# A change to a kernel

A Trainium2 kernel in Tile. Each change is traced through the code before it is run; then its result is given, and at the end why.

## The inputs

From the reference program:

~~~python
D_MODEL = 1024
BATCH = 1
SEQ = 512
DEPTH = 2
GRID_W = 64
CTX_LEN = 256
HEAD_DIM = 64
ATTN_DIM = D_MODEL // 2
N_Q_HEADS = ATTN_DIM // HEAD_DIM
N_KV_HEADS = N_Q_HEADS // 4
Q_PER_KV = N_Q_HEADS // N_KV_HEADS
KV_DIM = N_KV_HEADS * HEAD_DIM
GMLP_DIM = D_MODEL - ATTN_DIM
GMLP_GROUP_DIM = 128
N_GMLP_GROUPS = GMLP_DIM // GMLP_GROUP_DIM
CHUNK = 128
MIX_DIM = ATTN_DIM + GMLP_DIM
IN_DIM = ATTN_DIM + 2 * KV_DIM + 2 * GMLP_DIM
FF_DIM = 4 * D_MODEL
Q_BLOCK = 128
ROPE_THETA = 10000.0
EPS = 1e-6
N_MOD = 6
kernel_name = "hybrid_gmlp_gqa_prefix_dit"
_drawn_inputs = setup_inputs
def setup_inputs(seed: int = 0) -> dict:
    key = jax.random.key(seed)
    ks = jax.random.split(key, 17)
    f32 = jnp.float32
    nrm = lambda k, shape, s: (jax.random.normal(k, shape, f32) * s)
    gain = lambda k, shape: 1.0 + 0.02 * jax.random.normal(k, shape, f32)
    return {
        "x": nrm(ks[0], (BATCH, SEQ, D_MODEL), 1.0),
        "c": nrm(ks[1], (BATCH, D_MODEL), 1.0),
        "ctx": nrm(ks[2], (BATCH, CTX_LEN, D_MODEL), 1.0),
        "c_ctx": nrm(ks[3], (D_MODEL,), 1.0),
        "w_mod": nrm(ks[4], (DEPTH, D_MODEL, N_MOD * D_MODEL), D_MODEL ** -0.5),
        "b_mod": nrm(ks[5], (DEPTH, N_MOD * D_MODEL), 0.02),
        "norm1_g": gain(ks[6], (DEPTH, D_MODEL)),
        "w_in": nrm(ks[7], (DEPTH, D_MODEL, IN_DIM), D_MODEL ** -0.5),
        "q_norm_g": gain(ks[8], (DEPTH, HEAD_DIM)),
        "k_norm_g": gain(ks[9], (DEPTH, HEAD_DIM)),
        "gmlp_norm_g": gain(ks[10], (DEPTH, GMLP_DIM)),
        "w_spatial": nrm(ks[11], (DEPTH, N_GMLP_GROUPS, CHUNK, CHUNK), CHUNK ** -0.5),
        "b_spatial": gain(ks[12], (DEPTH, N_GMLP_GROUPS, CHUNK)),
        "w_out": nrm(ks[13], (DEPTH, MIX_DIM, D_MODEL), MIX_DIM ** -0.5),
        "norm2_g": gain(ks[14], (DEPTH, D_MODEL)),
        "w_ff1": nrm(ks[15], (DEPTH, D_MODEL, FF_DIM), D_MODEL ** -0.5),
        "w_ff2": nrm(ks[16], (DEPTH, FF_DIM, D_MODEL), FF_DIM ** -0.5),
    }
def setup_inputs(seed=0):
    import zlib
    import numpy as np
    out = dict(_drawn_inputs(seed))
    spreads = {}
    factors = {'ctx': 3.367,
     'norm1_g': 4.145,
     'q_norm_g': 8.0,
     'k_norm_g': 8.0,
     'gmlp_norm_g': 7.095,
     'b_spatial': 7.271,
     'norm2_g': 2.863}
    for name, (base, spread) in spreads.items():
        noise = np.random.default_rng([zlib.crc32(name.encode()), seed]).standard_normal(out[name].shape)
        drawn = base * np.exp(spread * noise) if base else spread * noise
        out[name] = __import__('jax').numpy.asarray(drawn.astype(out[name].dtype))
    for name, factor in factors.items():
        out[name] = (out[name] * factor).astype(out[name].dtype)
    return out
~~~

## The kernel

This version passes the check below. Parts that the changes do not touch are left out, as marked.

~~~python
from contextlib import ExitStack, nullcontext
import numpy as np
import concourse.bass as bass
import concourse.tile as tile
from concourse import mybir
from concourse._compat import with_exitstack
F32 = mybir.dt.float32
F32R = mybir.dt.float32r
I32 = mybir.dt.int32
AF = mybir.ActivationFunctionType
ALU = mybir.AluOpType
AX = mybir.AxisListType
D = 1024
KT = 8
SEQ = 512
CTX = 256
T = SEQ + CTX
DEPTH = 2
HD = 64
EPS = 1e-6
GELU_A = 0.044715
GELU_S = GELU_A * float(np.sqrt(2.0 / np.pi))
PK1 = {"c": (0, 8), "cc": (8, 16), "bmod": (16, 112), "ng": (112, 144), "gn": (144, 152), "ident": (152, 280), "sel": (280, 312)}
PK2 = {"qg": (0, 64), "kg": (64, 128), "bs": (128, 640)}
LATE = (3, None)
PAR = {"KF": 1, "XO": 1, "MS": 3, "KB": 6, "S0": 200.0, "S2": 1.0, "BK": 1, "CS": 0, "S1": 2400.0, "NS": 2, "CX": 0,
       "FM0": 'DA', "FM1": '', "FC": 7, "MP": [0, 1], "YC": [0, 1], "YK": [0], "RM": {}, "WP": ['out1', 'out0'],
# ... lines 28 to 34 stand in the diff
    return lambda: left.pop()() if left else None
class Flow:
    def __init__(self):
        self.vt = 0.0
        self.todo = []
        self.n = 0
        self.fillers = []
        self.busy = False
    def defer(self, delay, fn):
        self.n += 1
        self.todo.append((self.vt + delay, self.n, fn))
        self.todo.sort(key=lambda e: e[:2])
    def tick(self, ns=0.0):
        self.vt += ns
        if self.busy:
            return
        self.busy = True
        while self.todo and self.todo[0][0] <= self.vt:
            self.todo.pop(0)[2]()
        self.busy = False
    def fill(self, until):
        while self.vt < until:
# ... lines 57 to 66 left out
            self.tick()
    def fill0(self, until):
        while self.vt < until:
            self.vt = max(self.vt, min([until] + [e[0] for e in self.todo]))
            self.tick()
    def step(self):
        while self.fillers:
            try:
                if next(self.fillers[0]) != "wait":
                    break
                return
            except StopIteration:
                self.fillers.pop(0)
        self.tick()
    def drain(self):
        while self.todo:
            self.fill(self.todo[0][0] + 1e-6)
    def run_fillers(self):
        while self.fillers:
# ... lines 86 to 97 stand in the diff
        else:
            o += tok(l, 0)
# ... lines 100 to 108 stand in the diff
            o += mod(4) + mod(5)
            rest = mod(6) + mod(7) + mod(8) + mod(9) + mod(10) + mod(11)
            n = 0
            for c in FILL0:
                if c == "m":
                    o.append(rest.pop(0))
                elif c == "o":
                    if n % 4 == 0:
                        o.append(("out", 0, 0, n // 4))
# ... lines 118 to 123 left out
        for ch in range(8):
            if ch < 7:
                o.append(("ff1", l, ch * 4 + 4))
# ... lines 127 to 131 left out
def trunk(ctx: ExitStack, tc: tile.TileContext, xT, pk1, pk2, rope, wsT, w_mod, w_tok, w_u, w_out, w_ff1, w_ff2, outT):
    nc = tc.nc
    vec, act, pe, pool_e = nc.vector, nc.scalar, nc.tensor, nc.gpsimd
    fl = Flow()
    const = ctx.enter_context(tc.tile_pool(name="const", bufs=1))
    units = ctx.enter_context(tc.tile_pool(name="units", bufs=1))
    ring = ctx.enter_context(tc.tile_pool(name="ring", bufs=1))
    tmp = ctx.enter_context(tc.tile_pool(name="tmp", bufs=1))
    psum = ctx.enter_context(tc.tile_pool(name="psum", bufs=1, space=bass.MemoryType.PSUM))
    seq = [0]
    def nm(s):
        seq[0] += 1
        return f"{s}_{seq[0]}"
    def unit(tag, shape, dt=F32R):
        return units.tile(shape, dt, tag=tag, name=nm(tag))
    def tw(shape, dt=F32):
        return tmp.tile(shape, dt, tag="w", name=nm("w"), bufs=3)
    def tsm(shape, dt=F32):
        return tmp.tile(shape, dt, tag="s", name=nm("s"), bufs=3)
    def tk(shape, dt=F32R):
        return tmp.tile(shape, dt, tag="k", name=nm("k"), bufs=1)
    def small(n, dt=F32, tag="m", bufs=9):
        return tmp.tile([128, n], dt, tag=tag, name=nm(tag), bufs=bufs)
    def pa():
        return psum.tile([128, 1024], F32, tag="a", name=nm("pa"), bufs=2)
    def pb(shape=(128, 512)):
        return psum.tile(list(shape), F32, tag="b", name=nm("pb"), bufs=2)
    def pt(shape=(128, 512)):
        return psum.tile(list(shape), F32, tag="t", name=nm("pt"), bufs=2)
    def mm(out, a, b, start, stop, n):
        pe.matmul(out, a, b, start=start, stop=stop)
        fl.vt += max(n / 2.4, 113.0) + 3.0
    def split(hi, lo, src, eng=None):
        act.copy(hi, src)
        (eng or vec).tensor_tensor(out=lo, in0=src, in1=hi.bitcast(F32), op=ALU.subtract)
    order = block_order()
# ... lines 168 to 180 stand in the diff
                    nc.sync.dma_start(X[i][:, :, SEQ:T], xT[i][:, :, SEQ:T])
                state["pos"] += 1
                continue
            src = dram[key[0]]
            for i in key[1:]:
                src = src[i]
            early = EARLY[state["pos"]] if state["pos"] < len(EARLY) else None
            if early:
                raw = unit(early, [128, 1024], F32)
            elif key[0] == "mod":
                two = [ring.tile([128, 1024], F32, tag=t, name=nm(t), bufs=RING) for t in ("hi", "lo")]
                for i in range(2):
                    nc.sync.dma_start(two[i], w_mod[0, key[2], key[3] + i])
                ready.append((key, *two))
                state["pos"] += 1
                state["live"] += 1
                continue
            else:
                raw = ring.tile([128, 1024], F32, tag="raw", name=nm("raw"), bufs=2)
            nc.sync.dma_start(raw, src)
            if key[0] == "mod":
                ready.append((key, raw, None))
                state["pos"] += 1
                continue
            hi = ring.tile([128, 1024], F32R, tag="hi", name=nm("hi"), bufs=RING)
            lo = ring.tile([128, 1024], F32R, tag="lo", name=nm("lo"), bufs=RING)
# ... lines 207 to 217 left out
    def take(*key):
        if not ready:
            settle()
        k, hi, lo = ready.pop(0)
        assert k == key, (k, key)
        return hi, lo
    def release(n=1):
        state["freed"] += n
        fl.defer(PAR["REL"], settle)
# ... lines 227 to 235 left out
        vec.tensor_tensor(out=t, in0=y, in1=y, op=ALU.mult)
        vec.scalar_tensor_tensor(out=t, in0=t, scalar=-0.703952253, in1=v, op0=ALU.mult, op1=ALU.mult)
        vec.scalar_tensor_tensor(out=y, in0=t, scalar=1.681914091, in1=y, op0=ALU.add, op1=ALU.mult)
        vec.tensor_tensor(out=t, in0=y, in1=y, op=ALU.mult)
        vec.tensor_tensor(out=r, in0=t, in1=v, op=ALU.mult)
        vec.tensor_scalar(t, r, 0.375, -1.25, op0=ALU.mult, op1=ALU.add)
        vec.tensor_tensor(out=t, in0=t, in1=r, op=ALU.mult)
        vec.scalar_tensor_tensor(out=y, in0=t, scalar=1.875, in1=y, op0=ALU.add, op1=ALU.mult)
# ... lines 244 to 246 left out
    P1 = lambda k: c1[:, PK1[k][0]:PK1[k][1]]
    ident = P1("ident")
    ones = const.tile([128, 128], F32, name="ones")
# ... lines 250 to 252 left out
    X = [unit(f"X{i}", [128, 2, T], F32) for i in range(4)]
# ... lines 254 to 259 left out
    vec.scalar_tensor_tensor(out=sc, in0=sc, scalar=1.0, in1=cin, op0=ALU.add, op1=ALU.mult)
# ... lines 261 to 265 left out
    def mod_chunk(l, j, lag=1200.0):
        ps = pb()
        ns = PAR["NS"] if j < 4 else 4
        rows = ns * 32
        for kb in range(0, 4, ns // 2):
# ... lines 271 to 292 left out
    def mod_wide(l):
        raw = tk([128, 2, 512], F32)
# ... lines 295 to 299 left out
        for j in range(12):
            conds = range(2 if j < 4 else 1)
            acc = unit("C1", [128, 2, 512], F32)
# ... lines 303 to 334 left out
    def mod_store(l, j, src, nc_=2):
        b0 = PK1["bmod"][0] + l * 48 + j * 4
        vec.tensor_tensor(out=modT[l][:, j * 4:j * 4 + 4, 0:nc_], in0=src, in1=c1[:, b0:b0 + 4].unsqueeze(2).broadcast_to([128, 4, nc_]), op=ALU.add)
        if j // 2 in (1, 4):
            w, k0 = (0 if j // 2 == 1 else 1), (j % 2) * 4
            g0 = PK1["ng"][0] + (l * 2 + w) * 8 + k0
            vec.scalar_tensor_tensor(out=Amod[l][w][:, k0:k0 + 4, 0:nc_], in0=modT[l][:, j * 4:j * 4 + 4, 0:nc_], scalar=1.0,
                                     in1=c1[:, g0:g0 + 4].unsqueeze(2).broadcast_to([128, 4, nc_]), op0=ALU.add, op1=ALU.mult)
    cx = kv0 = None
    ET = mybir.EngineType
    EN = {"D": ET.DVE, "P": ET.PE, "A": ET.Activation, "G": ET.Pool}
# ... lines 346 to 348 left out
    def run(gen):
        for _ in gen:
            fl.tick()
    class Norm:
        def __init__(self, l, w, off, n, cond):
            self.l, self.w, self.off, self.n, self.cond = l, w, off, n, cond
            self.acc = None
            self.tagn = 1 << (2 * l + w)
        def step(self, k):
            off, n = self.off, self.n
            if k == 0:
                tg = "acc0" if off == 0 else "acc1"
                self.acc = tmp.tile([128, n], F32, tag=tg, name=nm(tg), bufs=1)
                act.activation(self.acc, xk(0)[:, off:off + n], AF.Square)
                return
            sq = (tw if self is cx and PAR['SQ'] else tsm)([128, n])
# ... lines 365 to 377 stand in the diff
            r = rsqrt(v, o, self.l)
            o = 0
            for a in every:
                a.diag(r[:, o:o + a.n // 128])
                o += a.n // 128
        def diag(self, r):
            nt = self.n // 128
# ... lines 385 to 390 left out
        def apply(self, h, ks=range(KT), between=None):
            l, w, off, n, cond = self.l, self.w, self.off, self.n, self.cond
            B = lambda k: modT[l][:, w * 24 + k, cond:cond + 1]
            def low(k, t):
                (pool_e if k % 2 < PAR['LP'].get('%d%d%d' % (l, w, off // 256), 0) else vec).scalar_tensor_tensor(out=h[k][:, 1, off:off + n], in0=t, scalar=B(k), in1=h[k][:, 0, off:off + n].bitcast(F32), op0=ALU.add, op1=ALU.subtract)
            last = None
            for k in ks:
                t = tsm([128, n])
                vec.scalar_tensor_tensor(out=t, in0=xk(k)[:, off:off + n], scalar=Amod[l][w][:, k, cond:cond + 1], in1=self.bc[:, 0:n], op0=ALU.mult, op1=ALU.mult)
                act.activation(h[k][:, 0, off:off + n], t, AF.Identity, bias=B(k))
# ... lines 401 to 406 left out
        def finish_later(self, h, d1=None):
            def one():
                self.sums()
                fl.defer(d1 or PAR["N1%d%d" % (self.l, self.w)], two)
            def two():
                self.bcast()
                self.apply(h)
            fl.defer(PAR["N0%d%d" % (self.l, self.w)], one)
# ... lines 415 to 421 stand in the diff
            if k // 4 not in self.wb:
                self.wb[k // 4] = take(*self.key, k // 4)
            hi, lo = self.wb[k // 4]
            c = slice((k % 4) * 256, (k % 4 + 1) * 256)
            hk = self.h[k]
            return lambda ts: ((hk[:, 0, ts], hi[:, c]), (hk[:, 0, ts], lo[:, c]), (hk[:, 1, ts], hi[:, c]))
        def bank(self, tp):
            ps = (pt if self.early else pb)((128, 2, 256))
            self.left -= 1
            for t in range(2):
                ts = slice((tp * 2 + t) * 128, (tp * 2 + t + 1) * 128)
                for k in range(KT):
                    for i, (a, b) in enumerate(self.passes(k)(ts)):
                        mm(ps[:, t, :], a, b, k == 0 and i == 0, k == KT - 1 and i == 2, 256)
                    if k % 4 == 3:
                        if self.left == 0 and t == 1:
                            release()
                        fl.tick()
            self.sink(tp, ps)
            fl.tick()
        def wide(self, ks=range(KT)):
            if 0 in ks:
                self.left -= 2
                self.ps = [pa().rearrange("p (t n) -> p t n", t=2) for _ in range(2)]
            for k in ks:
                for t in range(4):
                    ts = slice(t * 128, t * 128 + 128)
                    for i, (a, b) in enumerate(self.passes(k)(ts)):
                        mm(self.ps[t // 2][:, t % 2, 0:256], a, b, k == 0 and i == 0, k == KT - 1 and i == 2, 256)
                fl.tick()
# ... lines 452 to 457 stand in the diff
        for whi, wlo, rhi, rlo in pairs:
            for a, b in ((whi, rhi), (whi, rlo), (wlo, rhi)):
                mm(dst, a, b[:, off:off + n], i == 0, i == tot - 1, n)
                i += 1
    def w8(wb, R):
        whi, wlo = wb
        return [(whi[:, k * 128:k * 128 + 128], wlo[:, k * 128:k * 128 + 128], R[k][:, 0, :], R[k][:, 1, :]) for k in range(KT)]
    def w4(wb, m, R):
        whi, wlo = wb
        o = (m % 2) * 128
        return [(whi[:, k * 256 + o:k * 256 + o + 128], wlo[:, k * 256 + o:k * 256 + o + 128], R[k][:, 0, :], R[k][:, 1, :]) for k in range(4)]
    def consts(l):
        k2 = const.tile([128, 640], F32, tag="k2", name=nm("k2"))
        nc.scalar.dma_start(k2, pk2[l])
        P2 = lambda k: k2[:, PK2[k][0]:PK2[k][1]]
        cs = tw([128, 2, 4, 32])
        nc.scalar.dma_start(cs, rope)
        G = const.tile([128, 2, 2, 4, 64], F32, tag="G", name=nm("G"))
# ... lines 476 to 482 left out
        wr = ring.tile([128, 512], F32, tag="raw", name=nm("raw"), bufs=2)
# ... lines 484 to 491 left out
    def layer(l, h, nxt, K, kv=None, kv0=0):
        last = l == DEPTH - 1
        TQ = SEQ if last else T
        NP = TQ // 256
        dense = DENSE[l]
        nd, dn = len(dense), dense[0][1]
        P2, G, ws, gnh = K
# ... lines 499 to 501 left out
        Q = []
        def qk(ps4, tp, nh, which):
            sq = tsm([128, 2, nh, 64])
            act.activation(sq, ps4, AF.Square)
            ss = small(2 * nh)
            vec.tensor_reduce(out=ss.rearrange("p (a b) -> p a b", b=nh), in_=sq, axis=AX.X, op=ALU.add)
            t1 = tw([128, 2, nh, 64])
            if tp < 2:
                bcast = lambda a: a.unsqueeze(2).broadcast_to([128, 2, nh, a.shape[-1]])
                vec.tensor_tensor(out=t1, in0=ps4, in1=bcast(G[:, which, 0, tp * 2:tp * 2 + 2, :]), op=ALU.mult)
                t2 = tsm([128, 2, nh, 64])
                for hf in range(2):
                    o, i = slice(hf * 32, hf * 32 + 32), slice(32 - hf * 32, 64 - hf * 32)
                    vec.tensor_tensor(out=t2[:, :, :, o], in0=ps4[:, :, :, i], in1=bcast(G[:, which, 1, tp * 2:tp * 2 + 2, o]), op=ALU.mult)
                (pool_e if l in PAR['R1'] else vec).tensor_tensor(out=t1, in0=t1, in1=t2, op=ALU.add)
            else:
                g = P2(("qg", "kg")[which]).unsqueeze(1).unsqueeze(1).broadcast_to([128, 2, nh, 64])
                vec.tensor_tensor(out=t1, in0=ps4, in1=g, op=ALU.mult)
            vec.tensor_scalar(ss, ss, 1.0 / HD, EPS, op0=ALU.mult, op1=ALU.add)
            r = rsqrt(ss, 2 * nh, l)
            (pool_e if l in PAR['R2'] else vec).tensor_tensor(out=t1, in0=t1, in1=r.rearrange("p (a b) -> p a b", b=nh).unsqueeze(3).broadcast_to([128, 2, nh, 64]), op=ALU.mult)
            return t1
        def stack(t1, nh, which):
            stk = tk([128, 2, nh, 192 if which else 128])
            act.copy(stk[:, :, :, 0:64], t1)
            (pool_e if l in PAR['SK'] else vec).tensor_tensor(out=stk[:, :, :, 64:128], in0=t1, in1=stk[:, :, :, 0:64].bitcast(F32), op=ALU.subtract)
            if which:
                act.copy(stk[:, :, :, 128:192], t1)
            return stk
        def turn(stk, tp, plan):
            for dst, hs in plan:
                p = pt()
                for i, (hh, c0) in enumerate(hs):
                    for t in range(2):
                        o = i * 256 + t * 128
                        pe.transpose(p[:, o:o + 128], stk[:, t, hh, c0:c0 + 128].bitcast(F32), ident)
                act.copy(dst[:, :, tp * 256:tp * 256 + 256], p.rearrange("p (h t) -> p h t", h=2))
            fl.vt += 110.0 * 4 * len(plan)
        turns = []
        def turned(t1, nh, which, tp, plan):
            late = []
            @once
            def one():
                stk = stack(t1, nh, which)
                late.append(once(lambda: turn(stk, tp, plan)))
                fl.defer(PAR["TURN%d" % l], late[0])
            def all_of_it():
                one()
                late[0]()
            turns.append(all_of_it)
            fl.defer(PAR["QK%d" % l], one)
        def sink_kv(tp, ps):
            t1 = qk(ps[:, :, 0:128].rearrange("p t (h d) -> p t h d", d=64), tp, 2, 1)
            vps = ps[:, :, 128:256].rearrange("p t (h d) -> p t h d", d=64)
            vd = V[:, tp * 2:tp * 2 + 2]
# ... lines 557 to 576 stand in the diff
        with region('kv%d' % l):
            kv.wide(range(kv0, KT))
        U = [unit(f"C{i}", [128, 2, T], F32) for i in range(2)]
        def gelu2(dst, src, shape):
            t = tsm(shape)
            act.activation(t, src, AF.Square)
            vec.scalar_tensor_tensor(out=t, in0=t, scalar=1.0 / GELU_A, in1=src, op0=ALU.add, op1=ALU.mult)
            act.activation(t, t, AF.Tanh, scale=GELU_S)
            if dst is None:
                dst = t
            vec.scalar_tensor_tensor(out=dst, in0=t, scalar=1.0, in1=src, op0=ALU.add, op1=ALU.mult)
            return dst
        upart = {}
        def u_part(m, part):
            off, n = ((0, SEQ), (SEQ, CTX))[part]
            if part == 0:
                upart[m] = take("u", l, m)
            ps = (pt if PAR["BK"] == 2 and m and not part else pb)()[:, 0:n]
            fm_mms(ps, w8(upart[m], h), off, n)
            if part:
                release()
            fl.tick()
            gelu2(U[m // 2][:, m % 2, off:off + n], ps, [128, n])
        def u_tile(m):
            wb = take("u", l, m)
            ps = pb() if nd == 1 and m < 2 else pa()
            for i, (off, n) in enumerate(dense):
                fm_mms(ps[:, i * 512:i * 512 + n], w8(wb, h), off, n)
                if i == nd - 1:
                    release()
                fl.tick()
                u, src = U[m // 2][:, m % 2, off:off + n], ps[:, i * 512:i * 512 + n]
                if m == LATE[l]:
                    v = gelu2(None, src, [128, n])
                    pool_e.tensor_tensor(out=u, in0=v, in1=u, op=ALU.mult)
# ... lines 612 to 620 stand in the diff
                    vec.bn_stats(out=st[:, i, :], in_=v[:, i * 128:i * 128 + 128])
                    vec.bn_aggr(out=mv[:, i, :], in_=st[:, i, :])
                ve = small(4)
                vec.tensor_scalar(ve, mv[:, :, 1], 4 * EPS, None, op0=ALU.add)
# ... lines 625 to 633 stand in the diff
                    mx = pt((128, 2, 256))
                    for g in range(2):
                        for t in range(2):
                            c = slice(t * 256 + g * 128, t * 256 + g * 128 + 128)
                            w = slice((gp * 2 + g) * 128, (gp * 2 + g) * 128 + 128)
                            for i, (a, b) in enumerate(((0, 0), (0, 1), (1, 0))):
                                mm(mx[:, g, t * 128:t * 128 + 128], vg[:, a, c], ws[:, b, w], i == 0, i == 2, 128)
                    u = U[gp][:, :, tp * 256:tp * 256 + 256]
                    e = tsm([128, 2, 256])
                    for g in range(2):
                        G_ = gp * 2 + g
                        to = u if G_ == LATE[l] else e
                        vec.scalar_tensor_tensor(out=to[:, g, :].rearrange("p (t q) -> p t q", t=2), in0=mx[:, g, :].rearrange("p (t q) -> p t q", t=2),
                                                 scalar=gnh[:, G_:G_ + 1], in1=P2("bs")[:, G_ * 128:G_ * 128 + 128].unsqueeze(1).broadcast_to([128, 2, 128]),
                                                 op0=ALU.mult, op1=ALU.add)
                    gs = [g for g in range(2) if gp * 2 + g != LATE[l]]
                    gs = slice(gs[0], gs[-1] + 1)
# ... lines 651 to 666 stand in the diff
                elif s[0] in "wx":
                    u_part(int(s[1]), "wx".index(s[0]))
# ... lines 669 to 688 stand in the diff
                if s < e:
                    xs = xk(m)[:, s:e]
                    vec.scalar_tensor_tensor(out=xs, in0=src[:, s - off:e - off], scalar=modT[l][:, i * 8 + m, cond:cond + 1], in1=xs, op0=ALU.mult, op1=ALU.add)
        def proj4(keys, R, i, passes, bank, post=None, gates=None):
            wbs = {}
            for pi, parts in enumerate(passes):
                while gates and not gates[pi]():
                    yield "wait"
                for m in range(8):
                    if m // 2 not in wbs:
                        wbs[m // 2] = take(*keys, m // 2)
                    for q, (off, n) in enumerate(parts):
                        if bank == "b":
                            dst = pb()[:, 0:n]
                        else:
                            if q == 0:
                                banks = [pb(), pt()] if m % 3 == 2 else (lambda p: [p[:, 0:512], p[:, 512:1024]])(pa())
                            dst = banks[q][:, 0:n]
                        fm_mms(dst, w4(wbs[m // 2], m, R), off, n)
                        gate(i, m, off, n, dst)
                        if pi == len(passes) - 1 and q == len(parts) - 1 and m % 2:
                            release()
# ... lines 711 to 714 left out
        def attn_tile(j, blk, hh, qt, st):
# ... lines 716 to 720 left out
            ps = pa()
# ... lines 722 to 735 left out
            def second():
# ... lines 737 to 740 left out
                step = min(3, nkt)
                for k0 in range(0, nkt, step):
# ... lines 743 to 745 left out
                    src = tp_[:, 0:step * 128].rearrange("p (a b) -> p a b", b=128)
# ... lines 747 to 751 left out
            def third():
                if hh == 0:
                    st["mix"] = tmp.tile([128, 256], F32, tag="mix", name=nm("mix"), bufs=1)
# ... lines 755 to 758 left out
                for kt in range(nkt):
                    for s in (pth, ptl):
                        mm(o[:, 0:256], V[:, koff // 128 + kt, kvh, :], s[:, kt, :], n == 0, n == 2 * nkt - 1, 256)
                        n += 1
                if hh == 1:
                    for q in range(2):
                        pe.transpose(o[:, 256 + q * 128:384 + q * 128], st["rc", q], ident)
                    fl.vt += 220.0
                t = tmp.tile([64, 256], F32, tag="pv", name=nm("pv"), bufs=1)
                act.copy(t, o[64:128, 0:256])
                vec.tensor_tensor(out=mix[hh * 64:hh * 64 + 64, :], in0=o[0:64, 0:256], in1=t, op=ALU.add)
                if hh == 1:
                    vec.tensor_tensor(out=mix, in0=o[:, 256:512], in1=mix, op=ALU.mult)
                    b = slice(blk * 256, blk * 256 + 256)
                    split(Q[j][:, 0, b], Q[j][:, 1, b], mix, pool_e if l in PAR['QP'] else vec)
                    done[ctxq] += 1
            fl.defer(PAR["T%d" % l] if not ctxq else PAR["TC"], second)
# ... lines 776 to 782 stand in the diff
                    for hh in range(2):
                        for qt in range(2):
                            attn_tile(j, blk, hh, qt, st)
                            fl.tick()
                            if last:
                                goal += period
                                fl.fill(goal)
                            else:
                                goal = max(goal, fl.vt) + period
                                fl.step()
                                fl.fill0(goal)
        def gm_out():
            make_gm()
            yield from proj4(("out", l, 0), GM, 2, [dense], "b")
# ... lines 797 to 815 left out
        h2, held = [], []
# ... lines 817 to 828 left out
        fl.fillers = [gm_out(), proj4(("out", l, 1), Q, 2, [[p[0:2]] for p in order2], "b", outpost, gates)]
# ... lines 830 to 842 left out
        def relu2(m, src, off, n):
# ... lines 844 to 846 left out
            hi = hd[:, 0, off:off + n]
            lo = hd[:, 1, off:off + n]
            if len(src.shape) == 3:
                hi, lo = (a.rearrange("p (a b) -> p a b", a=src.shape[1]) for a in (hi, lo))
# ... lines 851 to 853 left out
        def ff1_first():
# ... lines 855 to 857 left out
            for pi, (off, n, _) in enumerate(order2):
                ps = [pa() for _ in range(2)]
# ... lines 860 to 873 left out
                fl.drain()
        def ff1(m):
            wb = take("ff1", l, m)
            ps = pa()
# ... lines 878 to 885 left out
            src = ps.rearrange("p (a b) -> p a b", a=2)[:, 0:nd, 0:dn] if nd > 1 else ps[:, 0:dn]
            relu2(m, src, 0, TQ)
        fl.drain()
# ... lines 889 to 926 left out
        ET = mybir.EngineType
        eng = {"": (), "D": {ET.DVE}, "PD": {ET.PE, ET.DVE}, "P": {ET.PE}, "DQ": {ET.DVE, ET.Pool}, "DA": {ET.DVE, ET.Activation}, "DAG": {ET.DVE, ET.Activation, ET.Pool}, "A": {ET.Activation}, "AG": {ET.Activation, ET.Pool}, "DG": {ET.DVE, ET.Pool}, "G": {ET.Pool}, "PDA":{ET.PE, ET.DVE, ET.Activation}}[PAR["FM%d" % l]]
        if eng:
            with tc.manual_schedule(engines=eng):
# ... lines 931 to 935 left out
    def start():
        nonlocal held
        for k in range(KT):
            lat.step(k)
        run(mod_chunk(0, 0, PAR["S0"]))
        lat.sums()
        run(mod_chunk(0, 2, PAR["S2"]))
        convert()
        lat.bcast()
        fl.tick(PAR["S2"])
# ... lines 946 to 953 stand in the diff
            if k == 3:
                convert()
            kv0.wide([k])
            fl.tick()
        fl.tick(1.0)
        lat.apply(h0, range(4, KT), lambda k: convert() if k == 6 else None)
        for k in range(KT if PAR['CL'] == 1 else 0):
            cx.step(k)
        if PAR["CS"] == 0:
            cx.sums()
        kv0.wide(range(4, PAR["KB"]))
        if PAR["CS"] == 1:
            cx.sums()
# ... lines 967 to 969 left out
    lat, cx = Norm(0, 0, 0, 512, 0), Norm(0, 0, 512, 256, 1)
    h0 = [unit(f"A{k}", [128, 2, T]) for k in range(8)]
    kv0 = TokProj(0, 0, h0, 3, None)
    ET = mybir.EngineType
# ... lines 974 to 981 left out
    held = None
# ... lines 983 to 988 left out
def _layout(x, c, ctx, c_ctx, w_mod, b_mod, norm1_g, w_in, q_norm_g, k_norm_g, gmlp_norm_g, w_spatial, b_spatial,
            w_out, norm2_g, w_ff1, w_ff2):
    A = lambda a: np.asarray(a)
    C = np.ascontiguousarray
    f = np.float32
    L = DEPTH
    o = {}
    xt = np.concatenate([A(x)[0].T, A(ctx)[0].T], axis=1)
    o["xT"] = C(xt.reshape(4, 2, 128, T).transpose(0, 2, 1, 3))
    col = lambda v: A(v).reshape(-1, 128).T
    ng = np.stack([A(norm1_g), A(norm2_g)], 1)
    o["pk1"] = C(np.concatenate([col(A(c)[0]), col(c_ctx), col(b_mod), col(ng), col(gmlp_norm_g), np.eye(128, dtype=f), np.tile(np.eye(32, dtype=f), (4, 1))], axis=1))
    perm = np.arange(64).reshape(2, 2, 16).transpose(1, 0, 2).reshape(64)
    rows = lambda a: np.broadcast_to(a[:, None, :], (L, 128, a.shape[-1]))
    o["pk2"] = C(np.concatenate([rows(A(q_norm_g)[:, perm]), rows(A(k_norm_g)[:, perm]), rows(A(b_spatial).reshape(L, 512))], axis=2))
    r = np.repeat(np.arange(SEQ // 64, dtype=f), 64)
    cl = np.tile(np.arange(64, dtype=f), SEQ // 64)
    inv = (10000.0 ** (-np.arange(16, dtype=f) / 16)).astype(f)
    ang = np.stack([r[:, None] * inv, cl[:, None] * inv], axis=1).astype(f).reshape(4, 128, 32)
    o["rope"] = C(np.stack([np.cos(ang), np.sin(ang)]).astype(f).transpose(2, 0, 1, 3))
    o["wsT"] = C(A(w_spatial).transpose(0, 3, 1, 2).reshape(L, 128, 512))
    o["w_mod"] = C(A(w_mod).reshape(L, 4, 2, 128, 12, 512).transpose(0, 4, 1, 3, 2, 5).reshape(L, 12, 4, 128, 1024))
    w = A(w_in)
# ... lines 1012 to 1018 stand in the diff
    o["w_ff1"] = C(A(w_ff1).reshape(L, 8, 128, 32, 128).transpose(0, 3, 2, 1, 4).reshape(L, 32, 128, 1024))
    o["w_ff2"] = C(A(w_ff2).reshape(L, 8, 4, 128, 4, 256).transpose(0, 1, 4, 3, 2, 5).reshape(L, 8, 4, 128, 1024))
    return o
def kernel(**inputs):
    import concourse.bacc as _bacc
    from concourse.bass_utils import run_bass_kernel_spmd as _run
    nc = _bacc.Bacc("TRN2", target_bir_lowering=False, num_devices=1, dynamic_dma_scratch_size=1024)
    lay = _layout(**inputs)
    arrays, args = {}, []
    for name in _ORDER:
        a = lay[name]
        arrays[f"in_{name}"] = a
        args.append(nc.dram_tensor(f"in_{name}", a.shape, mybir.dt.from_np(a.dtype), kind="ExternalInput").ap())
# ... lines 1032 to 1035 left out
    o = np.asarray(r.results[0]["out_T"]).reshape(D, SEQ)
    return np.ascontiguousarray(o.T)[None]
~~~

## The check

Each version is built for the chip and then run in the instruction-level simulator with its race detector on. The run must end, and the outputs must be finite and agree with the reference within bounds. A version can fail by a data race, a semaphore race, a deadlock, NaN or inf, wrong values, a read of memory that it has not written, or a refusal by the build. The simulator fills memory that was never written with NaN and refuses most reads of bytes that still belong to an earlier tile. Tile gives a tile its slot at its first write; tiles of one tag take their slots in the order in which the code first writes them, while other ready work may be reordered; a deadlock over slots is found when the kernel is built.

## Change 1, to the kernel above

~~~diff
--- before.py
+++ after.py
@@ -28,7 +28,7 @@
        "QP": [1], "R1": [1], "R2": [1], "SK": [0], "VG": [], "VL": [0], "LP": {}, "SQ": 0, "CL": 0, "MQ": 0,
        "FG0": [[0, 1], [2, 3]], "FG1": [[0, 1], [2], [3]], "QK0": 10000.0, "QK1": 9300.0, "TURN0": 3600.0,
        "TURN1": 5800.0, "G0": 13600.0, "G1": 22100.0, "T0": 6600.0, "T1": 7000.0, "TC": 1000.0, "PV0": 3100.0,
-       "PV1": 9800.0, "NC": 21600.0, "REL": 4100.0, "MV": 260.0, "NP": 14, "P0": 1600.0, "P1": 3400.0, "PC": 1300.0,
+       "PV1": 9800.0, "NC": 12000.0, "REL": 4100.0, "MV": 260.0, "NP": 14, "P0": 1600.0, "P1": 3400.0, "PC": 1300.0,
        "N001": 3500.0, "N010": 1800.0, "N011": 2000.0, "N101": 2600.0, "N110": 2000.0, "N111": 3900.0}
 def once(fn):
     left = [fn]
@@ -86,12 +86,12 @@
             self.fill(self.vt + 1.0)
 FILL0 = "mmoooooooomomom.mom.mom.mom.mo.oo"
 EARLY = [f"A{i}" for i in range(7, 3, -1)] + [f"B{i}" for i in range(7)] + ["C0", "C1"] + [f"A{i}" for i in range(7, 3, -1)]
-PLAN = (("w0", "w1", "x0", "kv", "A0", "u2", "A1", "A2", "x1", "B0", "B1", "B2"),
-        ("u0", "u3", "A0", "A1", "kv", "u1", "u2", "B0", "B1"))
+PLAN = (("w0", "w1", "x0", "kv", "x1", "G0", "u2", "G1", "G2"),
+        ("u0", "u3", "u1", "kv", "G0", "u2", "G1"))
 def block_order():
     o = []
     mod = lambda j: [("mod", 0, j, kb) for kb in range(0, 4, 1 if j < 4 else 2)]
-    tok = lambda l, g: [("tok", l, g, kb) for kb in range(2)]
+    tok = lambda l, g: [("tok", l, b) for b in ((0, 1), (2, 3, 4, 5), (6, 7, 8, 9))[g]]
     for l in range(DEPTH):
         if l == 0:
             o += mod(0) + mod(2) + tok(0, 0)[:1] + mod(1) + mod(3) + [("ctx",)] * (not PAR["XO"]) + tok(0, 0)[1:] + [("ctx",)] * PAR["XO"]
@@ -100,9 +100,9 @@
         for s in PLAN[l]:
             if s[0] in "uw":
                 o.append(("u", l, int(s[1])))
-            elif s in ("A0", "B0"):
-                o += tok(l, 3 if s == "A0" else 4)
-        o += tok(l, 1) + tok(l, 2)
+            elif s == "G0":
+                o += tok(l, 2)
+        o += tok(l, 1)
         if LATE[l] is not None:
             o.append(("u", l, LATE[l]))
         if l == 0:
@@ -168,13 +168,13 @@
     dram = {"mod": w_mod, "tok": w_tok, "u": w_u, "out": w_out, "ff1": w_ff1, "ff2": w_ff2}
     state = {"pos": 0, "live": 0, "freed": 0}
     ready = []
-    RING = 4
+    RING = 5
     held = []
     def convert():
         if held:
             split(*held.pop(0))
     def pump():
-        while state["live"] < RING and state["pos"] < len(order):
+        while state["live"] < (RING if held is None else 4) and state["pos"] < len(order):
             key = order[state["pos"]]
             if key == ("ctx",):
                 for i in range(4):
@@ -365,13 +365,24 @@
             act.activation(sq, xk(k)[:, off:off + n], AF.Square)
             eng = pool_e if k < 7 and PAR["NP"] & self.tagn or self is cx else vec
             eng.tensor_tensor(out=self.acc, in0=self.acc, in1=sq, op=ALU.add)
+        def pairs(self):
+            off, n = self.off, self.n
+            for i in range(4):
+                sq = tsm([128, 2, n]) if i else tmp.tile([128, 2, n], F32, tag="acc1", name=nm("acc1"), bufs=1)
+                act.activation(sq, X[i][:, :, off:off + n], AF.Square)
+                if i:
+                    pool_e.tensor_tensor(out=self.two, in0=self.two, in1=sq, op=ALU.add)
+                else:
+                    self.two = sq
         def sums(self, *others):
             every = (self,) + others
             ps = pt()
             o = 0
             for a in every:
                 for t in range(a.n // 128):
-                    pe.matmul(ps[:, o:o + 1], a.acc[:, t * 128:(t + 1) * 128], ones[:, 0:1], start=True, stop=True)
+                    parts = [a.acc] if a.acc is not None else [a.two[:, 0], a.two[:, 1]]
+                    for i, p in enumerate(parts):
+                        pe.matmul(ps[:, o:o + 1], p[:, t * 128:(t + 1) * 128], ones[:, 0:1], start=i == 0, stop=i == len(parts) - 1)
                     o += 1
             v = small(o)
             vec.tensor_scalar(v, ps[:, 0:o], 1.0 / D, EPS, op0=ALU.mult, op1=ALU.add)
@@ -415,7 +426,7 @@
     class TokProj:
         def __init__(self, l, grp, h, npair, sink):
             self.h, self.npair, self.sink, self.left = h, npair, sink, npair
-            self.key = ("tok", l, grp)
+            self.key = ("tok", l)
             self.wb = {}
             self.early = PAR["BK"] == 1 and kv0 is None
         def passes(self, k):
@@ -452,6 +463,28 @@
             if KT - 1 in ks:
                 for tp in range(2):
                     self.sink(tp, self.ps[tp][:, :, 0:256])
+    class TokWide:
+        def __init__(self, l, b0, h, npair, sink):
+            self.l, self.b0, self.h, self.npair, self.sink = l, b0, h, npair, sink
+            self.wb = []
+        def bank(self, tp):
+            ps = pa().rearrange("p (t n) -> p t n", t=2)
+            for kb in range(4):
+                if tp == 0:
+                    self.wb.append(take("tok", self.l, self.b0 + kb))
+                hi, lo = self.wb[kb]
+                for t in range(2):
+                    ts = slice((tp * 2 + t) * 128, (tp * 2 + t + 1) * 128)
+                    for k2 in range(2):
+                        k = kb * 2 + k2
+                        hk, c = self.h[k], slice(k2 * 512, k2 * 512 + 512)
+                        for i, (a, b) in enumerate(((hk[:, 0, ts], hi[:, c]), (hk[:, 0, ts], lo[:, c]), (hk[:, 1, ts], hi[:, c]))):
+                            mm(ps[:, t, :], a, b, k == 0 and i == 0, k == KT - 1 and i == 2, 512)
+                    if t and tp == self.npair - 1:
+                        release()
+                    fl.tick()
+            self.sink(tp, ps)
+            fl.tick()
     DENSE = {0: ((0, 384), (384, 384)), 1: ((0, 512),)}
     def fm_mms(dst, pairs, off, n):
         tot, i = 3 * len(pairs), 0
@@ -557,20 +590,14 @@
             act.copy(vd[:, :, :, 0:64], vps)
             vec.tensor_tensor(out=vd[:, :, :, 64:128], in0=vps, in1=vd[:, :, :, 0:64].bitcast(F32), op=ALU.subtract)
             turned(t1, 2, 1, tp, [(kA, [(0, 0), (1, 0)]), (kB, [(0, 64), (1, 64)])])
-        def sink_q(grp):
-            def f(tp, ps):
-                if tp == 0:
-                    for f_ in mixes if grp else ():
-                        f_()
-                    if not grp:
-                        for f_ in mixes[0:NP]:
-                            f_()
-                        for g in range(2):
-                            split_gm(g, f"G{g}", pool_e)
-                    Q.extend(unit(f"B{3 + grp * 2 + i}", [128, 2, T]) for i in range(2))
-                t1 = qk(ps.rearrange("p t (h d) -> p t h d", d=64), tp, 4, 0)
+        def sink_q(tp, ps):
+            if tp == 0:
+                for f_ in mixes:
+                    f_()
+                Q.extend(unit(f"B{3 + i}", [128, 2, T]) for i in range(4))
+            for grp in range(2):
+                t1 = qk(ps[:, :, grp * 256:grp * 256 + 256].rearrange("p t (h d) -> p t h d", d=64), tp, 4, 0)
                 turned(t1, 4, 0, tp, [(Q[grp * 2 + i], [(2 * i, 0), (2 * i + 1, 0)]) for i in range(2)])
-            return f
         if kv is None:
             kv = TokProj(l, 0, h, 3, None)
         kv.sink = sink_kv
@@ -612,9 +639,9 @@
                 else:
                     gelu2(u, src, [128, n])
         mixes = []
-        def sink_g(gp):
-            def f(tp, ps):
-                v = gelu2(None, ps.rearrange("p t n -> p (t n)"), [128, 512])
+        def sink_g(gp, tp, v):
+            if True:
+                v = v.rearrange("p t n -> p (t n)")
                 st = small(24, tag="bn", bufs=2).rearrange("p (a b) -> p a b", b=6)
                 mv = small(8, tag="mv", bufs=2).rearrange("p (a b) -> p a b", b=2)
                 for i in range(4):
@@ -625,9 +652,9 @@
                 r = rsqrt(ve, 4, l)
                 for i in range(4):
                     (pool_e if l in PAR['VG'] else vec).tensor_scalar(v[:, i * 128:i * 128 + 128], v[:, i * 128:i * 128 + 128], mv[:, i, 0:1], r[:, i:i + 1], op0=ALU.subtract, op1=ALU.mult)
-                if len(mixes) > 1:
-                    mixes[-2]()
-                vg = unit(("B5", "B6")[len(mixes) % 2], [128, 2, 512])
+                if len(mixes) > 3:
+                    mixes[-4]()
+                vg = unit(f"B{3 + len(mixes) % 4}", [128, 2, 512])
                 split(vg[:, 0, :], vg[:, 1, :], v, pool_e if l in PAR['VL'] else vec)
                 @once
                 def mixing():
@@ -651,16 +678,12 @@
                     pool_e.tensor_tensor(out=u[:, gs], in0=e[:, gs], in1=u[:, gs], op=ALU.mult)
                 mixes.append(mixing)
                 fl.defer(PAR["G%d" % l], mixing)
-            return f
-        GM = []
-        def split_gm(g, home, eng):
-            gm = unit(home, [128, 2, T])
-            src = U[g // 2][:, g % 2, 0:TQ]
-            act.copy(gm[:, 0, 0:TQ], src)
-            eng.tensor_tensor(out=gm[:, 1, 0:TQ], in0=src, in1=gm[:, 0, 0:TQ].bitcast(F32), op=ALU.subtract)
-            GM.append(gm)
+        def sink_gates(tp, ps):
+            vs = [gelu2(None, ps[:, :, gp * 256:gp * 256 + 256], [128, 2, 256]) for gp in range(2)]
+            for gp in range(2):
+                sink_g(gp, tp, vs[gp])
         with region('proj%d' % l):
-            gproj = {}
+            gproj = TokWide(l, 6, h, NP, sink_gates)
             for s in PLAN[l]:
                 if s[0] == "u":
                     u_tile(int(s[1]))
@@ -669,20 +692,21 @@
                 elif s == "kv":
                     kv.bank(2)
                 else:
-                    gp = "AB".index(s[0])
-                    if s[1] == "0":
-                        gproj[gp] = TokProj(l, 3 + gp, h, NP, sink_g(gp))
-                    gproj[gp].bank(int(s[1]))
+                    gproj.bank(int(s[1]))
         with region('q%d' % l):
-            for g in range(2):
-                qp = TokProj(l, 1 + g, h, NP, sink_q(g))
-                for tp in range(NP):
-                    qp.bank(tp)
+            qp = TokWide(l, 2, h, NP, sink_q)
+            for tp in range(NP):
+                qp.bank(tp)
             if LATE[l] is not None:
                 u_tile(LATE[l])
+        GM = []
         def make_gm():
-            for g in range(2, 4):
-                split_gm(g, f"A{g}", pool_e if g > 2 or l == 0 else vec)
+            for g in range(4):
+                gm = unit(f"A{g}", [128, 2, T])
+                src = U[g // 2][:, g % 2, 0:TQ]
+                act.copy(gm[:, 0, 0:TQ], src)
+                (pool_e if g > 1 else vec).tensor_tensor(out=gm[:, 1, 0:TQ], in0=src, in1=gm[:, 0, 0:TQ].bitcast(F32), op=ALU.subtract)
+                GM.append(gm)
         def gate(i, m, off, n, src):
             for a, b, cond in ((0, SEQ, 0), (SEQ, T, 1)):
                 s, e = max(a, off), min(b, off + n)
@@ -776,7 +800,7 @@
         def attention(blks, period):
             goal = fl.vt
             for j in range(4):
-                for f in turns[0:3 + NP * (1 + j // 2)]:
+                for f in turns:
                     f()
                 for blk in blks:
                     st = {}
@@ -946,8 +970,7 @@
         lat.apply(h0, range(4))
         kv0.passes(0)
         run(mod_chunk(0, 1, PAR["S1"]))
-        for k in range(KT if PAR['CL'] == 0 else 0):
-            cx.step(k)
+        cx.pairs()
         g = mod_chunk(0, 3, 1.0)
         for k in range(4):
             next(g)
@@ -1012,7 +1035,8 @@
     wq = w[:, :, 0:512].reshape(L, D, 8, 64)[..., perm].reshape(L, D, 512)
     wk = w[:, :, 512:640].reshape(L, D, 2, 64)[..., perm].reshape(L, D, 128)
     wt = np.concatenate([wk, w[:, :, 640:768], wq, w[:, :, 1280:1792]], axis=2)
-    o["w_tok"] = C(wt.reshape(L, 2, 4, 128, 5, 256).transpose(0, 4, 1, 3, 2, 5).reshape(L, 5, 2, 128, 1024))
+    rows2 = lambda a, n: a.reshape(L, D // 128 // n, n, 128, a.shape[-1]).transpose(0, 1, 3, 2, 4).reshape(L, D // 128 // n, 128, 1024)
+    o["w_tok"] = C(np.concatenate([rows2(wt[:, :, 0:256], 4), rows2(wt[:, :, 256:768], 2), rows2(wt[:, :, 768:1280], 2)], axis=1))
     o["w_u"] = C(w[:, :, 768:1280].reshape(L, 8, 128, 4, 128).transpose(0, 3, 2, 1, 4).reshape(L, 4, 128, 1024))
     wo = A(w_out).reshape(L, 2, 4, 128, 4, 256).transpose(0, 1, 4, 3, 2, 5).reshape(L, 2, 4, 128, 1024)
     o["w_out"] = C(wo[:, ::-1])
~~~

### Trace

1. The hunks in order.
 - PAR: `NC` 21600 to 12000.
 - PLAN and block order: paired gate banks `G0..G2`, and `tok` keys become `("tok", l, b)`, b = 0..9.
 - RING 4 to 5 (tags hi, lo, 4 KiB each), with `pump` capped at 4 while `held` is not None.
 - `pairs` adds a [128,2,256] tile in `acc1`; `sums` gets a two-part matmul.
 - `TokProj.key` shortens. `TokWide` is new: one `pa` tile, two banks.
 - `sink_q` handles both groups; `sink_g` takes v; vg moves to B3..B6.
 - `GM` moves from G0, G1, A2, A3 to A0..A3.
 - Attention forces all `turns`; `start` calls `cx.pairs()`; `w_tok` is repacked.

2. `NC`. Its user is not printed. A shorter delay emits its function earlier, so any reader stays behind it. Whether its inputs are emitted before 12000 is not visible.

3. Do the early positions shift? `mod(0)` takes 0-3, `mod(2)` 4-7, tok block 0 takes 8, `mod(1)` 9-12, `mod(3)` 13-16, block 1 takes 17, ctx 18. `tok(0,0)` still has two entries, so EARLY's 17 names fall as before.

4. Does `take` match the order? Layer 0 order: 0, 1, then u0, u1, 6..9, u2, 2..5, u3. Use: `kv0` takes ("tok",0,0) and ("tok",0,1); w0 and w1 take u0 and u1; `bank(0)` takes 6+kb; u2; `qp` takes 2+kb; LATE takes u3. Layer 1: 0, 1, u0, u3, u1, 6..9, u2, 2..5. Both agree.

5. Does the ring suffice? `TokWide` releases only at `tp == self.npair - 1`, so 6..9 stay live across u2: 4 + 1 = 5. With 4 slots u2 could not enter. After `held = None` the test gives RING = 5, and the `held = []` in `layer` is local. One of 2..5 may enter when u2 is freed; the last gate bank frees four before `qp` needs the second. u3 beside 2..5 is again 5. In `start`, `held` is a list, so the cap is 4 as before and ctx is pumped at the same point. The body of `settle` is left out.

6. Layout. `rows2(a,4)` gives L,2,128,(4·256) and `rows2(a,2)` gives L,4,128,(2·512): ten blocks of [128,1024]. Block 6+kb holds k rows 2kb and 2kb+1, read as `hi[:, k2*512:+512]` with `k = kb*2+k2`. q is columns 256:768 and the gates 768:1280, as b0 = 2 and 6 expect. The kv blocks keep four k rows of 256, matching `TokProj.passes`.

7. PSUM in `TokWide`. `pa` is 4 KiB; `ps[:, t, :]` is 512 fp32, one bank. The two t groups are open together with a start each, in different banks. The Trainium skill's PSUM page says a first-matmul flag clears only its own 2 KiB bank, so neither disturbs the other. Start comes at k=0, i=0 and stop at k=7, i=2. Tags a, b and t total 4+2+2 = 8 banks.

8. `sums` with two parts: column o gets start on part 0 and stop on part 1. Column 1's start clears column 0's bits after that group has closed, and the data stay. The parts are `two[:,0]` and `two[:,1]`, [128,256] fp32 in SBUF, with every i added by Pool. `cx.acc` stays None because no `step` runs with CL 0. `X` ctx columns are loaded by the same pump point as before. Whether `diag` reads `self.acc` is on left-out lines.

9. Does a gate mixing read U before u2 writes it? Mix 1 (gp=1, tp 0) reads `U[1][:, 0]`. It is deferred by 13600 from the G0 sink. u2 costs 48·163 = 7824; late kv turns add at most 3·880 = 2640. The last tick inside u2 is at about 10464, below 13600, so u2's write is emitted first. In layer 1 the delay is 22100 against 24·216 = 5192.

10. vg slots. Layer 0 makes six: B3, B4, B5, B6, B3, B4. At len 4 `mixes[-4]` is mix 0 (B3), at len 5 mix 1 (B4): each old reader is emitted before its tag is reused. `sink_q` at tp 0 runs all six before Q takes B3..B6. Layer 1 makes four with no reuse. Could h sit in B3 or B4? Q took them while h was still being read by q banks, so no.

11. Tag s has 3 slots. `vs` holds two; a forced mixing needs one `e`: exactly three. `e` dies in its Pool multiply without needing `vs[0]`'s slot. In the gp=1 call, `vs[0]` has already been split. No cycle follows.

12. Tag w has 3 slots. Each q sink leaves two `t1` tiles until `one`, at 10000 (9300 in layer 1). A bank costs 48·216.3 = 10382 and its last tick runs both `one`s before the next sink, so two are live.

13. Tag k has 1 slot. Two `one`s fall due together, so stack b is written before turn a in the code. Stack b waits for turn a's transposes, which need stack a, `ident` and a t bank, none of them from stack b. The ACT copy out of PSUM is not needed for the release. `RM` is empty and the printed `manual_schedule` stands in the FF part, so the wait resolves under the scheduler.

14. Turns. The list is kv×3, then grp 0 and 1 alternating by tp, so the old prefix would be wrong; `for f in turns` forces all, with `once` guarding repeats.

15. Mixer operands. v is contiguous [128,2,256], flattened to t·256+g·128, which is mixing's `c`. `gelu2` reads one PSUM operand per DVE instruction; Pool touches SBUF only. Late u3 multiplies after all six mixings.

16. GM on A0..A3. `make_gm` runs in the `gm_out` filler, after h's last read in `u_tile(3)` or in `qp`. A tile is 6144 B like h. The homes of attention's `pth`, `ptl` and of h2 are left out; if they named A0 or A1 a slot wait could appear, but nothing printed shows that.

17. Space: ring +8192, acc1 +1024, G0 and G1 −12288, net −3072 B.

18. No printed line yields a fault. The riskiest accesses are the five-block hold across u2, closed by `RING if held is None else 4`, and GM on A0 and A1, only partly visible. The forecast is a pass, with a slot deadlock as the main alternative.

Verdict before the run: it passes the check (chance of passing: 77 in 100).

### Result

The version passed the check.

## Why change 1 passed

A near version deadlocked:

~~~text
DeadlockException: Deadlock detected!
Tile k_1691_9835 (needed by I-9836, InstTensorCopy from kernel.py::559) is waiting for a slot of tag 'k' of pool 'tmp' (bufs=1); all of that tag's slots are held by k_1678_9792.
Tile pa_1724_9960 (needed by I-9961, InstMatmult from kernel.py::162) is waiting for a slot of tag 'a' of pool 'psum' (bufs=2); all of that tag's slots are held by pa_1705_9890, pa_1714_9930.
Tile w_1707_9897 (needed by I-9899, InstActivation from kernel.py::754) is waiting for a slot of tag 'w' of pool 'tmp' (bufs=3); all of that tag's slots are held by w_1681_9799, w_1686_9813, w_1696_9857.
[cut]
~~~

From that version to this one:

~~~diff
--- before.py
+++ after.py
@@ -175,5 +175,5 @@
             split(*held.pop(0))
     def pump():
-        while state["live"] < RING and state["pos"] < len(order):
+        while state["live"] < (RING if held is None else 4) and state["pos"] < len(order):
             key = order[state["pos"]]
             if key == ("ctx",):
@@ -572,5 +572,5 @@
             fl.vt += 110.0 * 4 * len(plan)
         turns = []
-        def turned(t1, nh, which, tp, plan, need=0):
+        def turned(t1, nh, which, tp, plan):
             late = []
             @once
@@ -582,5 +582,5 @@
                 one()
                 late[0]()
-            turns.append((need, all_of_it))
+            turns.append(all_of_it)
             fl.defer(PAR["QK%d" % l], one)
         def sink_kv(tp, ps):
@@ -598,5 +598,5 @@
             for grp in range(2):
                 t1 = qk(ps[:, :, grp * 256:grp * 256 + 256].rearrange("p t (h d) -> p t h d", d=64), tp, 4, 0)
-                turned(t1, 4, 0, tp, [(Q[grp * 2 + i], [(2 * i, 0), (2 * i + 1, 0)]) for i in range(2)], grp)
+                turned(t1, 4, 0, tp, [(Q[grp * 2 + i], [(2 * i, 0), (2 * i + 1, 0)]) for i in range(2)])
         if kv is None:
             kv = TokProj(l, 0, h, 3, None)
@@ -801,7 +801,6 @@
             goal = fl.vt
             for j in range(4):
-                for need, f in turns:
-                    if need <= j // 2:
-                        f()
+                for f in turns:
+                    f()
                 for blk in blks:
                     st = {}
~~~

The change makes each q sink queue two turned tiles, group 0 and then group 1, while tag `k` has `bufs=1`. A stack's slot is freed only by the transposes in its own `turn`, and those write `pt()` tiles, which are also first written in code order. The design holds only while turns are emitted in the order of their stacks. `for f in turns: f()` keeps that order, and `@once` skips what has already run. The deferred path keeps it too, because both groups use the same delays.

The near version ran `if need <= j // 2: f()`, so `j` = 0 and `j` = 1, two heads each, forced the kv and group 0 turns only. A group 1 stack whose `one` had run, but whose turn had not, kept the slot. The next forced group 0 call wrote a new stack, and its turn came earlier in code order than the turn that would free the slot.

The message shows this. `k_1691_9835` waits for the slot held by `k_1678_9792`, and the waits on tags `a` and `w` stand behind it. The likely pair is group 1's first stack and group 0's next one, in layer 1, where no late `u_tile` lets the pending turn fall due first. The message names neither group nor layer. The two versions also differ in the cap in `pump`, but no printed line of the message names a ring tag. The rule comes from the stated order of first writes within a tag and from the message.

On a chip. No chip run of this version is shown, and a pass in the simulator leaves that open.

The trace in hindsight. The forecast was right, but its reasons only partly reach the risk. Step 13 comes closest: it finds two stacks on one slot and sees that turn a needs nothing from stack b. Step 14 sees that `for f in turns` forces all, and gives as reason that the old prefix would be wrong. Neither step says that turns must leave in the order of their stacks, nor that forcing a subset can deadlock. Step 18 ranks the five-block hold and GM on A0 and A1 as riskiest, yet the near run broke on tag `k`.

Step 8 is false in "with every i added by Pool": only i = 1, 2, 3 are added, and i = 0 becomes `self.two`.

Steps 2, 5, 8 and 16 leaned on left-out lines. The pass settles their doubts for this simulator and build only.

To carry over. When a change reorders deferred producers that share a one-slot tag, check that every path that forces them early, above all one that forces a subset, emits each tile's last reader before the next tile's consumer in code order.
